# Transformer encoder layer with windowed attention, convolution branch and gated feed-forward

A Trainium2 kernel in Tile, and a series of changes to it. Each change is traced through the code, then its result is given.

The kernel computes one encoder layer for two sequences of 1024 and 256 tokens, with large matmuls done as seven block products (the `Sevens` class and `DORDER`) instead of eight. Most fp32 operands are split by `split2` into a high and a low `F32R` part, ScalarE copying the high part and VectorE subtracting for the low one, and `passes` accumulates the TensorE matmuls, mostly three per operand pair, in PSUM. For the down projection, 77 steps q (seven products of `NH` = 11 blocks) stream through rings: `hr` with eight slots for raw loads, and `wd` and `fd` with seven each for split weights and activations. `dn_next` prepares operands six steps ahead of `dn_mm`, `dn_evict` folds each finished product into the `ys` tiles, and `at_step` hangs residual and normalisation work on chosen q. The framework derives all semaphores and slot waits from the tile accesses in the order in which the code writes them.

## The inputs

The reference program's inputs, by name, type and shape:

~~~text
x_prompt: float32 [1, 1024, 1024]
x_sample: float32 [1, 256, 1024]
w_in: float32 [1, 1024, 5120]
b_in: float32 [1, 5120]
attn_rpb: float32 [1, 8, 15, 31]
sc_conv_w: float32 [1, 3, 512]
sc_conv_b: float32 [1, 512]
w_br_attn: float32 [1, 512, 1024]
w_br_conv: float32 [1, 512, 1024]
w_o: float32 [1, 1024, 1024]
b_o: float32 [1, 1024]
ln1_g: float32 [1, 1024]
ln1_b: float32 [1, 1024]
ffn_w_up: float32 [1, 1024, 5632]
ffn_b_up: float32 [1, 5632]
ffn_conv_w: float32 [1, 3, 5632]
ffn_conv_b: float32 [1, 5632]
ffn_w_down: float32 [1, 2816, 1024]
ffn_b_down: float32 [1, 1024]
ln2_g: float32 [1, 1024]
ln2_b: float32 [1, 1024]
~~~

## The kernel

This version passes the check below. Parts that the changes do not touch are left out, as marked.

~~~python
import math
from contextlib import ExitStack
import concourse.bass as bass
import concourse.tile as tile
from concourse import mybir
from concourse._compat import with_exitstack
from concourse.masks import make_identity
F32 = mybir.dt.float32
F32R = mybir.dt.float32r
BF16 = mybir.dt.bfloat16
AF = mybir.ActivationFunctionType
ALU = mybir.AluOpType
PSUM = bass.MemoryType.PSUM
DRAM = bass.MemoryType.DRAM
P = 128
D = 1024
NK = D // P
SEQS = (1024, 256)
T = sum(SEQS)
TP = SEQS[0]
NT = T // P
FFT = 22
NP = 4
ALPHA = 2.0 ** 0.25
EPS = 1e-5
QSCALE = 64 ** -0.5
BIG = 3.0e38
LAG_T, LAG_V = 5, 7
CHUNKS = ((0, 512), (512, 512), (1024, 256))
PARTS = (slice(0, TP), slice(TP, T))
V_BIN, V_BUP, V_CW, V_CB, V_SW, V_SB, V_G1, V_B1 = 0, 40, 84, 216, 260, 272, 276, 284
NV = 292
@with_exitstack
def encoder_kernel(ctx: ExitStack, tc: tile.TileContext, a: dict, y_prompt, y_sample):
    nc = tc.nc
    def pool(name, side="left", bufs=1, space=None):
        kw = {} if space is None else {"space": space}
        if space is None:
            kw["side"] = side
        return tc.alloc_tile_pool(name=name, bufs=bufs, reuse_waits="tile", **kw)
    ET = mybir.EngineType
    HALF, HT = T // 2, NT // 2
    const = pool("const")
    dram = ctx.enter_context(tc.tile_pool(name="dram", bufs=1, space=DRAM))
    def passes(out, ops, first=True, last=True):
        n = len(ops)
        for i, (l, r) in enumerate(ops):
            nc.tensor.matmul(out, lhsT=l, rhs=r, start=(first and i == 0), stop=(last and i == n - 1))
    def block_view(t, cs):
        if cs.start < TP:
            return t[:, :TP].rearrange("p (r c q) -> p c r q", r=16, c=8)[:, cs.start // P:cs.stop // P]
        return t[:, TP:T].rearrange("p (r c q) -> p c r q", r=4, c=8)
    def blocked(ap, cs):
        return ap.rearrange("p (c r q) -> p c r q", q=8, r=16 if cs.start < TP else 4)
    def diff(dst, p, q):
        nc.vector.tensor_tensor(dst, p, q, ALU.subtract)
    def split2(hi, lo, src):
        nc.scalar.copy(hi, src)
        diff(lo, src, hi.bitcast(F32))
    def split3(x, k, src):
        split2(*(o[:, k, :].rearrange("p (t c) -> p t c", c=P) for o in x), src)
    ORDER = (1, 2, 6, 7, 4, 5, 3)
    class Sevens:
        def __init__(self, seq, st, xops, uw, src, raw_tile, sum_tile, c_tile):
            self.seq, self.st, self.xops, self.uw, self.src = seq, st, xops, uw, src
            self.raw_tile, self.sum_tile, self.c_tile = raw_tile, sum_tile, c_tile
# ... lines 67 to 70 left out
        def at_slot(self, n, f):
            self.later.setdefault(n, []).append(f)
        def run_slot(self, n):
            todo = self.later.get(n, [])
            while todo:
                todo.pop(0)()
        def load(self, i, g):
            if i < self.pairs:
                self.raws[i, g] = self.raw_tile(i, g)
                nc.sync.dma_start(out=self.raws[i, g], in_=self.src(i, g))
        def blocks(self, i):
            return [self.raws[i, g][:, c * 512:(c + 1) * 512] for g in range(2) for c in range(2)]
        def sums_a(self, i):
            if i < self.pairs:
                a11, a12, a21, a22 = self.blocks(i)
                self.sums[i] = self.sum_tile(i)
                nc.gpsimd.tensor_tensor(self.sums[i], a21, a22, ALU.add)
                nc.gpsimd.tensor_tensor(a21, a11, a21, ALU.subtract)
        def weights(self, n):
# ... lines 90 to 95 left out
            wh, wl = self.wops[n] = [self.uw.tile([P, 512], F32R, tag=tag, name=tag, bufs=3) for tag in ("uh", "ul")]
# ... lines 97 to 106 left out
        def product(self, n):
            ps = self.st[n % 4 // 2].tile([P, 2, 512], F32, tag="st", name="ps_x7")
# ... lines 109 to 135 left out
    warm = vp.tile([P, 512], BF16, name="warm")
    nc.vector.memset(warm, 0.0)
    wps = pa.tile([P, 512], F32, tag="pa", name="ps_w")
    for n in range(8):
        nc.tensor.matmul(wps, lhsT=warm[:, :P], rhs=warm, start=True, stop=True)
    def pair_of(p, pl):
        return [p.tile([P, 4, HALF], F32R, name=f"x{part}{pl}") for part in "hl"]
# ... lines 143 to 145 left out
    for tag in ("uh", "ul"):
        uw.tile([P, 512], F32R, tag=tag, name=tag, bufs=3)
    def up_tile(tag, dt=F32):
        return up.tile([P, T], dt, tag=tag, name=tag, bufs={"c0": 2, "c1": 1, "o": 3, "wr": 2}[tag])
# ... lines 150 to 152 left out
    def xblock(k, h):
        return xr[k][:, h * HALF:(h + 1) * HALF].rearrange("p (t c) -> p t c", c=P)
    def load_x(k):
        raw = vp.tile([P, 512], F32, tag="raw", name="wvraw", bufs=2)
        wv[k] = [vp.tile([P, 512], F32R, name=f"wv{part}{k}") for part in "hl"]
# ... lines 158 to 168 left out
    def differ(k):
        b11, b12, b21, b22 = (xblock(k + r, h) for r in (0, 4) for h in range(2))
        diff(b12, b12, b11)
        diff(b22, b22, b12)
        diff(b11, b22, b11)
        diff(b21, b21, b22)
        split3(xops[6], k, b22)
    def v_mm(ps, t, k):
        (xh, xl), c = xops[plain[k // 4, t // HT]], slice(t % HT * P, (t % HT + 1) * P)
        passes(ps, [(xh[:, k % 4, c], wv[k][0]), (xl[:, k % 4, c], wv[k][0]), (xh[:, k % 4, c], wv[k][1])],
               first=(k == 0), last=(k == NK - 1))
    NPAIR = 18
    TILES = ([(j, 4 + j) for j in range(NP)] + [(12, 20), (13, 21), (16, 17), (14, 22), (15, 23), (18, 19)] +
# ... lines 182 to 184 left out
    pr7 = Sevens(seq, st, xops, uw, lambda i, g: a["w_in"][TILES[i][g]],
                 lambda i, g: uw.tile([P, 1024], F32, tag=f"ur{g}", name="ur", bufs=2),
                 lambda i: uw.tile([P, 512], F32, tag="us", name="us"),
                 lambda i, g: up_tile(f"c{g}"))
    v_dram = dram.tile([NT, P, 512], F32, name="v_dram")
    ps = {t: pa.tile([P, 512], F32, tag="pa", name="ps_v") for t in range(8)}
    KPAIRS = (0, 4, 1, 5, 2, 6, 3, 7)
# ... lines 192 to 200 left out
    vec = const.tile([P, NV], F32, name="vec")
    nc.sync.dma_start(out=vec, in_=a["vecs"])
    ident = const.tile([P, P], F32, name="ident")
    make_identity(nc, ident)
    def v(i):
        return vec[:, i:i + 1]
    qb = const.tile([P, NP], F32, name="qb")
# ... lines 208 to 211 left out
    t44 = const.tile([P, 2 * FFT], F32, name="t44")
    nw2 = const.tile([P, 2 * FFT], F32, name="nw2")
# ... lines 214 to 223 left out
    def wd_tile():
        return wdp.tile([P, 2, 512], F32, tag="wd", name="wd", bufs=2)
    vts = {}
    def v_out(t):
        vts[t // 2] = vts.get(t // 2) or wd_tile()
        vt = vts[t // 2][:, t % 2]
        nc.scalar.copy(vt, ps[t])
        nc.sync.dma_start(out=v_dram[t], in_=vt)
# ... lines 232 to 234 left out
    for t in range(8, NT):
        ps[t] = pa.tile([P, 512], F32, tag="pa", name="ps_v")
# ... lines 237 to 246 left out
    qk_dram = dram.tile([2 * NP, 3, 2, 64, T], F32, name="qk_dram")
    yc_dram = dram.tile([NP, P, T], F32, name="yc_dram")
    sg_dram = dram.tile([2, NK, P, T], F32, name="sg_dram")
    cvs = {}
    def shift_add(c, src, w0, w2, seqs=(0, 1)):
        for j in seqs:
            s, n = j * TP, SEQS[j]
            nc.vector.scalar_tensor_tensor(c[:, s + 1:s + n], src[:, s:s + n - 1], w0, c[:, s + 1:s + n], ALU.mult, ALU.add)
            nc.vector.scalar_tensor_tensor(c[:, s:s + n - 1], src[:, s + 1:s + n], w2, c[:, s:s + n - 1], ALU.mult, ALU.add)
    def bias(f):
        return v(V_BIN + f)
    def post_qk(j, e):
        def begin(g):
# ... lines 260 to 265 left out
            nc.scalar.copy(hi, c)
            keep(hi, ((0, 0),) if g == 0 else ((1, 0), (1, 1)))
            pr7.at_slot(e + 2 - g, lambda: low(g, c, hi))
        def low(g, c, hi):
            lo = up_tile("o", F32R)
            diff(lo, c, hi.bitcast(F32))
            keep(lo, ((0, 1),) if g == 0 else ((2, 0), (2, 1)))
        def keep(x, places):
            for m, half in places:
                for hh in range(2):
                    nc.sync.dma_start(out=qk_dram[2 * j + hh, m, half], in_=x[hh * 64:hh * 64 + 64, :].bitcast(F32))
        pr7.at_slot(e - 1, lambda: begin(1))
        pr7.at_slot(e, lambda: begin(0))
    def post_conv_in(i, ct, e):
        cu = []
        def product(part):
            u, gc = pr7.c[0][i], pr7.c[1][i]
            if part == 0:
                nc.scalar.activation(u, u, AF.Identity, bias=bias(12 + ct))
                nc.scalar.activation(gc, gc, AF.Identity, bias=bias(20 + ct))
                cu.append(up_tile("o"))
            cs = PARTS[part]
            nc.vector.tensor_tensor(block_view(cu[0], cs), blocked(gc[:, cs], cs), blocked(u[:, cs], cs), ALU.mult)
        def middle():
            cvs[ct] = up_tile("o")
            nc.scalar.activation(cvs[ct], cu[0], AF.Identity, bias=v(V_SB + ct), scale=v(V_SW + 4 + ct))
        def taps(j):
            shift_add(cvs[ct], cu[0], v(V_SW + ct), v(V_SW + 8 + ct), (j,))
        for n, f in ((0, lambda: product(0)), (1, lambda: product(1)), (1, middle), (2, lambda: taps(0)), (3, lambda: taps(1))):
            pr7.at_slot(e + n, f)
    def post_conv_out(i, ct, e):
        def begin(g):
            c = pr7.c[g][i]
            nc.scalar.activation(c, c, AF.Identity, bias=bias(16 + ct + g))
            for cs in PARTS:
                nc.vector.tensor_tensor(blocked(c[:, cs], cs), blocked(c[:, cs], cs), block_view(cvs[ct + g], cs), ALU.mult)
            nc.sync.dma_start(out=yc_dram[ct + g], in_=c)
        pr7.at_slot(e - 1, lambda: begin(1))
        pr7.at_slot(e + 1, lambda: begin(0))
    def post_gates(i, e):
        def gate(g):
            c, f = pr7.c[g][i], TILES[i][g]
            nc.scalar.activation(c, c, AF.Sigmoid, bias=bias(f))
            nc.sync.dma_start(out=sg_dram[(f - 24) // NK, (f - 24) % NK], in_=c)
        pr7.at_slot(e - 1, lambda: gate(1))
        pr7.at_slot(e, lambda: gate(0))
    NS = len(seq)
    for i, (f, _) in enumerate(TILES):
        e = pr7.pos[i, 3] + 1
        if f < NP:
# ... lines 316 to 324 left out
    for p, n in ((7, 0), (4, 1), (5, 2)):
        for k in range(4):
            src = {7: xblock(k, 0), 4: xblock(k + 4, 0), 5: xblock(k, 1)}[p]
            pr7.at_slot(n, lambda p=p, k=k, src=src: split3(xops[p], k, src))
    ycf, staged, head, vals = [], {}, {}, {}
    def yc_load(j):
        ycf.append(up_tile("o" if j < 3 else "wr"))
        nc.sync.dma_start(out=ycf[j], in_=yc_dram[j])
    def yc_split(j, cs):
        split2(yc[0][:, j, cs], yc[1][:, j, cs], ycf[j][:, cs])
    def head_load(h):
        if h >= 2 * NP:
            return
        staged[h, "m"] = tb.tile([P, 3, P], F32, tag="mm", name="mm", bufs=1)
        nc.sync.dma_start(out=staged[h, "m"], in_=a["tab_p"][h].rearrange("r q d k -> (r q) d k"))
        staged[h, "s"] = tb.tile([P, 2, 256], F32, tag="ms", name="ms", bufs=1)
        nc.sync.dma_start(out=staged[h, "s"], in_=a["tab_s"][h])
    def head_tiles(h):
        if h < 2 * NP:
            head[h] = [kqp.tile([P, T], F32R, tag=n, name=n, bufs=2) for n in ("q2", "k2", "kl")]
            for m in (1, 0, 2):
                nc.gpsimd.dma_start(out=head[h][m], in_=qk_dram[h, m].rearrange("a p t -> (a p) t"))
    def head_tables(h, step):
# ... lines 348 to 350 left out
        if step < 2:
            lo, m0 = ((P, 384), (0, 640))[step]
            t = tb.tile([P, 256], F32, tag="te", name="te", bufs=4)
            nc.gpsimd.tensor_tensor(t, mk[:, m0:m0 + 256], mf[:, lo:lo + 256], ALU.subtract)
        elif step == 2:
            t = tb.tile([P, 384], F32, tag="ti", name="ti", bufs=2)
            nc.gpsimd.tensor_tensor(t, mk[:, 0:384], mf, ALU.subtract)
        else:
            t = tb.tile([P, 2, 256], F32, tag="ts", name="ts", bufs=2)
            nc.gpsimd.tensor_tensor(t, mks, staged[h, "s"], ALU.subtract)
        staged[h, "t"] = staged.get((h, "t"), []) + [t]
        if step == 3:
            t0, t1, ti, ts = staged[h, "t"]
            head[h].append([t0] + [ti] * 6 + [t1] + [ts[:, f, :] for f in range(2)])
    def v_load(j):
        if j < NP:
            staged["v", j] = at.tile([P, NT, P], F32, tag="vf", name="vf", bufs=2)
            nc.sync.dma_start(out=staged["v", j], in_=v_dram[:, :, j * P:(j + 1) * P].rearrange("t p c -> p t c"))
    def v_split(j, part):
        if j < NP:
            if part == 0:
                vals[j] = [staged["v", j]] + [at.tile([P, NT, P], F32R, tag=tag, name=tag, bufs=2) for tag in ("vh", "vl")]
            vf, vh, vl = vals[j]
            ts = (slice(0, 5), slice(5, NT))[part]
            split2(vh[:, ts], vl[:, ts], vf[:, ts])
    PER, NU = 3 * 3 * NP, 20
    raws, wbr, mc = {}, {}, []
    def w_load(d):
        if d < 2 * NK:
            raws[d] = wsm.tile([P, 512], F32, tag="wraw", name="wraw", bufs=2)
            nc.sync.dma_start(out=raws[d], in_=a["w_brc" if d < NK else "w_bra"][d % NK])
        if d < NK:
            mc.append(ring.tile([P, T], F32, tag="m", name="mc"))
            nc.sync.dma_start(out=mc[d], in_=sg_dram[1, d])
    def w_split(d):
        if d:
            wbr[d] = [wsm.tile([P, 512], F32R, tag=tag, name=tag, bufs=2) for tag in ("wh", "wl")]
        split2(*wbr[d], raws[d])
    NH = FFT // 2
    wd_dram = dram.tile([8, NH, P, 2, 512], F32, name="wd_dram")
    w5_dram = dram.tile([NH, P, 512], F32, name="w5_dram")
    quarters = {}
    def wd_load(i):
        rows = [up_tile("o" if i > 3 and i % 2 == 0 else "wr") for r in range(2)]
        for r, t in enumerate(rows):
            nc.sync.dma_start(out=t[:, :D], in_=a["w_down"][(i + r * NH) * P:(i + r * NH + 1) * P, :])
        quarters[i] = [t[:, c * 512:(c + 1) * 512] for t in rows for c in range(2)]
    def wd_step(i, step):
        b11, b12, b21, b22 = quarters[i]
        p, src, minuend, less = ((5, b11, b12, b11), (2, b21, None, None), (3, b22, None, None), (7, b12, b22, b12),
                                 (6, b11, b22, b11), (4, b11, b21, b11))[step]
        if minuend is not None:
            diff(src, minuend, less)
        if p == 5:
            nc.sync.dma_start(out=w5_dram[i], in_=src)
        else:
            wd = wd_tile()
            split2(wd[:, 0].bitcast(F32R), wd[:, 1].bitcast(F32R), src)
            nc.sync.dma_start(out=wd_dram[p, i], in_=wd)
    for i in range(NH):
        first, gap = (14 * (i + 1) + 4, 2) if i < 4 else (73 + (i - 4) * 13 // 2, 1)
        pr7.at_slot(first - 3, lambda i=i: wd_load(i))
        for step in range(6):
            pr7.at_slot(first + step * gap, lambda i=i, step=step: wd_step(i, step))
    C0, REST = slice(0, 512), slice(512, T)
    for n, f in ((NS - 6, lambda: (yc_load(0), yc_load(1))), (NS - 5, lambda: (yc_load(2), yc_load(3)))):
        pr7.at_slot(n, f)
    for n in range(NS + 3):
# ... lines 419 to 426 left out
        if n == NS - 3:
# ... lines 428 to 436 left out
            def halves_tile(name):
                return [p.tile([P, NP, T], F32R, tag="g", name=name) for p in (gp_a, gp_b)]
            yc = halves_tile("yc")
            mk = tb.tile([P, 896], BF16, name="mk")
            mks = tb.tile([P, 2, 256], BF16, name="mks")
            head_tiles(0)
            head_load(0)
            nc.sync.dma_start(out=mk, in_=a["mask_p"])
            nc.sync.dma_start(out=mks, in_=a["mask_s"])
            wbr[0] = [wsm.tile([P, 512], F32R, tag=tag, name=tag, bufs=2) for tag in ("wh", "wl")]
            w_load(0)
            yc_split(0, C0)
            yc_split(1, C0)
        if n == NS - 2:
            yc_split(2, C0)
            yc_split(3, C0)
            yc_split(0, REST)
            for step in range(4):
                head_tables(0, step)
        if n == NS - 1:
            yc_split(1, REST)
# ... lines 458 to 472 left out
    at.tile([P, T], F32, tag="yaf", name="yaf", bufs=NP)
    v_load(0)
    at.tile([P, 1920], F32, name="spare")
    zeros = at.tile([P, 512], BF16, name="zeros")
    nc.vector.memset(zeros, 0.0)
    pending = []
    def emptied():
        while pending:
            pending.pop(0)()
    def stream():
        for d in range(NK):
# ... lines 484 to 486 left out
            for c0, cn in CHUNKS:
                cs = slice(c0, c0 + cn)
                ps = ch.tile([P, 512], F32, tag="ch", name="ps_ch")
                ops = [op for k in range(NP) for op in branch_ops(wbr[d], yc, k, cs)]
                for i, (l, r) in enumerate(ops):
                    nc.tensor.matmul(ps[:, :cn], lhsT=l, rhs=r, start=(i == 0), stop=(i == len(ops) - 1))
                    if i < len(ops) - 1:
                        yield
                emptied()
                pending.append(lambda m=m, ps=ps, cs=cs, cn=cn: nc.vector.tensor_tensor(m[:, cs], ps[:, :cn], m[:, cs], ALU.mult))
                if c0 == 0 and d + 1 < NK:
                    w_split(d + 1)
                yield
    def branch_ops(w, x, k, cs):
        (wh, wl), ks = w, slice(k * P, (k + 1) * P)
        return [(wh[:, ks], x[0][:, k, cs]), (wh[:, ks], x[1][:, k, cs]), (wl[:, ks], x[0][:, k, cs])]
    filler, filled = stream(), [0]
    def fill(n):
        for _ in range(n):
            next(filler, None)
            filled[0] += 1
    probs, turned, yas, banks = {}, {}, {}, {}
    def scores(n):
# ... lines 510 to 513 left out
        s_ps = ps_s.tile([P, 384], F32, tag="s", name="s_ps")
        cq, ck = slice(c * P, (c + 1) * P), slice(b0 * P, b1 * P)
        passes(s_ps[:, :nk], [(q2[:, cq], k2[:, ck]), (q2[:, cq], kl[:, ck])])
        st = at.tile([P, 4], F32, tag="stat", name="stat", bufs=12)
        sp = at.tile([P, 384], F32, tag="sp", name="sp", bufs=LAG_T + 3)
# ... lines 519 to 521 left out
    def exponents(n):
        sp, b0, st, nk = probs[n]
        nc.scalar.activation(sp[:, :nk], sp[:, :nk], AF.Exp, bias=st[:, 0:1], scale=-1.0, accum_out=st[:, 1:2])
    def normalise(n):
        sp, b0, st, nk = probs[n]
        nc.vector.reciprocal(st[:, 2:3], st[:, 1:2])
        nc.gpsimd.tensor_tensor(sp[:, :nk], sp[:, :nk], st[:, 2:3].to_broadcast([P, nk]), ALU.mult)
    def reached(m):
        b = m % 10
        return range(max(b - 1, 0), min(b + 2, 8)) if b < 8 else range(8, 10)
    def turn(m):
        b, qs = m % 10, reached(m)
        lone = {3: 2, 4: 0}.get(b)
        t_ps = ps_t.tile([P, 384], F32, tag="t", name="t_ps")
        for i, c in enumerate(qs):
            sp, b0 = probs[m - b + c][:2]
            nc.tensor.transpose(t_ps[:, i * P:(i + 1) * P], sp[:, (b - b0) * P:(b - b0 + 1) * P], ident)
        i0, i1 = (0, len(qs)) if lone is None else (0, 2) if lone else (1, 3)
        cs = slice(i0 * P, i1 * P)
        ph = at.tile([P, 384], F32R, tag="ph", name="ph", bufs=3)
        pl = at.tile([P, 384], F32R, tag="pl", name="pl", bufs=3)
# ... lines 543 to 545 left out
        if lone is not None:
            pt = at.tile([P, P], F32, tag="pt", name="pt", bufs=1)
            nc.vector.tensor_copy(pt, t_ps[:, lone * P:(lone + 1) * P])
        turned[m] = ph, pl, pt, lone, i0, i1
    def outputs(m):
# ... lines 551 to 554 left out
        def place(i, n):
            c = qs[i]
            return banks[c // 4][:, c % 4 * P:(c % 4 + n) * P]
        if b in (0, 3, 8):
            bank = ps_o.tile([P, 512], F32, tag="o", name="o_ps")
# ... lines 560 to 566 left out
        if b == 0 and hh == 0:
            yas[j] = at.tile([P, T], F32, tag="yaf", name="yaf", bufs=NP)
# ... lines 569 to 575 left out
    def ya_split(j, cs):
        split2(ya[0][:, j, cs], ya[1][:, j, cs], yas[j][:, cs])
# ... lines 578 to 631 left out
    def x_tile(name):
        return xqa.tile([P, 4, HALF], F32R, tag="x", name=name, bufs=8)
# ... lines 634 to 637 left out
    def gates_in(d):
        if d < NK:
            merged[d] = [tmp.tile([P, T], F32, tag="ga", name="ga"), None]
            nc.sync.dma_start(out=merged[d][0], in_=sg_dram[0, d])
    def wo_load(n):
        half, kk = divmod(n, 4)
        src = a["w_o"][kk * 256:(kk + 1) * 256, half * 512:(half + 1) * 512].rearrange("(k p) c -> p k c", p=P)
        woraws[n] = wpool.tile([P, 2, 512], F32, tag="wraw", name="woraw", bufs=2)
        nc.sync.dma_start(out=woraws[n], in_=src)
    def wo_split(n, eng):
        half, kk = divmod(n, 4)
        if half == 0:
            wh, wl = (ring.tile([P, 2, 512], F32R, tag="m", name=n) for n in ("woh", "wol"))
        elif kk == 0:
            wh, wl = (wpool.tile([P, 2, 512], F32R, tag="wl", name=n, bufs=2) for n in ("woh", "wol"))
        else:
            wh, wl = (wx.tile([P, 2, 512], F32R, name=f"{n}{kk}") for n in ("woh", "wol"))
# ... lines 655 to 657 left out
    def bra(d, cs, ps, ks, first, last):
        passes(ps, [op for k in ks for op in branch_ops(wbr[NK + d], ya, k, cs)], first=first, last=last)
    def merge(d, cs, ps):
        ga, mf = merged[d]
        nc.vector.tensor_tensor(ga[:, cs], ps, ga[:, cs], ALU.mult)
        eng = nc.vector if d == NK - 1 else nc.gpsimd
        eng.tensor_tensor(block_view(mf, cs), blocked(ga[:, cs], cs), blocked(mc[d][:, cs], cs), ALU.add)
    def merge_end(d):
        mf = merged[d][1]
        for c0, c1 in ((0, HALF), (HALF, TP), (TP, T)):
            h, o = c0 // HALF, c0 // HALF * HALF
            split2(*(x[:, d % 4, c0 - o:c1 - o] for x in mx[h][d // 4]), mf[:, c0:c1])
    def bank():
        return cc.tile([P, 512], F32, tag="cc", name="ps_ch")
# ... lines 672 to 683 left out
    for d in range(NK):
        merged[d][1] = tmp.tile([P, T], F32, tag="mf", name="mf")
# ... lines 686 to 710 left out
    yh = [p.tile([P, HT, D], F32, tag="g", name=n) for p, n in ((gp_a, "ya1"), (gp_b, "yb1"))]
    t7 = pool("t7", "right")
    wx = pool("wx", "right")
    bo = t7.tile([P, D], F32, name="bo")
    nc.scalar.dma_start(out=bo, in_=a["b_o"].to_broadcast([P, D]))
    x1_dram = dram.tile([NT, P, D], F32, name="x1_dram")
    h_dram = dram.tile([FFT, P, T], F32, name="h_dram")
    stats = [const.tile([P, 2, 6], F32, name=f"st{t}") for t in range(NT)]
    def yrow(t):
        return yh[t // HT][:, t % HT, :]
    def x_rows(t, cs):
        src, t0 = (a["x_prompt"], t) if t < 8 else (a["x_sample"], t - 8)
        return src[t0 * P:(t0 + 1) * P, cs]
    def lns_tile():
        return const.tile([P, 8], F32, tag="lns", name="lns", bufs=3)
    def ln_var(t, s):
        nc.vector.bn_aggr(s[:, 0:2], stats[t])
        nc.vector.tensor_scalar(s[:, 2:3], s[:, 1:2], EPS, None, ALU.add)
        nc.scalar.activation(s[:, 3:4], s[:, 2:3], AF.Sqrt)
    def ln_end(t, s, dst):
        mu, ve, r, e = s[:, 0:1], s[:, 2:3], s[:, 3:4], s[:, 4:5]
        nc.vector.reciprocal(r, r)
# ... lines 733 to 738 left out
    KORDER = (0, 4, 1, 5, 2, 6, 3, 7)
    def x1_step(k, t0, t1, rows=None):
        cn = (t1 - t0) * P
        pz = sm.tile([P, 512], F32, tag="sm", name="pz")
# ... lines 743 to 747 left out
    def wo_mm(ps, w, t, k):
        (wh, wl), (mh, ml) = w[k // 2], mx[t // HT][k // 4]
        c = slice(t % HT * P, (t % HT + 1) * P)
        passes(ps, [(mh[:, k % 4, c], wh[:, k % 2, :]), (ml[:, k % 4, c], wh[:, k % 2, :]), (mh[:, k % 4, c], wl[:, k % 2, :])],
               first=(k == 0), last=(k == NK - 1))
    xops = {}
    def xsplit(p, k, src):
        split3(xops[p], k, src)
    B = {(r, c): [yh[c][:, :, (4 * r + k) * P:(4 * r + k + 1) * P] for k in range(4)] for r in range(2) for c in range(2)}
# ... lines 757 to 760 left out
    early = [sm.tile([P, 512], F32, tag="sm", name="ps_o") for t in range(2)]
# ... lines 762 to 765 left out
    for t, half in [(0, 0), (1, 0), (0, 1), (1, 1)] + [(t, half) for t in range(2, NT) for half in range(2)]:
        cs = slice(half * 512, (half + 1) * 512)
        xb = t7.tile([P, 512], F32, tag="xb", name="xb", bufs=2)
# ... lines 769 to 772 left out
        else:
            ps = big.tile([P, 512], F32, tag="big", name="ps_o")
# ... lines 775 to 778 left out
        if t == 9 and half == 0:
            for k in range(4):
                diff(B[0, 1][k][:, 0:3, :], B[0, 1][k][:, 0:3, :], B[0, 0][k][:, 0:3, :])
        if t == NT - 1 and half == 1:
            break
# ... lines 784 to 804 left out
    first_raws = xqb.tile([P, 4 * HALF], F32, tag="x5h", name="ur")
    xops[5] = [None, xqb.tile([P, 4, HALF], F32R, name="xl5")]
    xops[4] = [xqb.tile([P, 4, HALF], F32R, name=f"x{part}4") for part in "hl"]
    t2 = xqb.tile([P, 4, HALF], F32, tag="x3h", name="t2")
    spare = xqb.tile([P, 4 * HALF], F32, tag="x3l", name="spare")
# ... lines 810 to 812 left out
    def raw_tile(i, g):
        return (first_raws[:, i * 1024:(i + 1) * 1024] if i < 2 and g == 0 else
                uw.tile([P, 1024], F32, tag=f"ur{g}", name="ur", bufs=2))
    def sum_tile(i):
        return spare[:, D + i * 512:D + (i + 1) * 512] if i < 2 else uw.tile([P, 512], F32, tag="us", name="us")
    def c_tile(i, g):
        if g == 0 and i == FFT - 1:
            return last_c
        return (uw, up)[g].tile([P, T], F32, tag="c", name="c", bufs=2)
# ... lines 822 to 826 left out
    def conv(i, g):
        f, c = i + g * FFT, (c1, c2)[g].pop(i)
        w0, w2 = cw[0][:, f:f + 1], cw[2][:, f:f + 1]
        o = obuf[:, (2 * i + g) % 4, :] if i < FFT - 2 else up.tile([P, T], F32, tag="o", name="o", bufs=2)
        nc.scalar.activation(o, c, AF.Identity, bias=beff[:, f:f + 1], scale=cw[1][:, f:f + 1])
        def taps(s, n):
            nc.vector.scalar_tensor_tensor(o[:, s + 1:s + n], c[:, s:s + n - 1], w0, o[:, s + 1:s + n], ALU.mult, ALU.add)
            nc.vector.scalar_tensor_tensor(o[:, s:s + n - 1], c[:, s + 1:s + n], w2, o[:, s:s + n - 1], ALU.mult, ALU.add)
        def ends():
            taps(TP, T - TP)
            e0, e2 = o[:, 0:T:TP], o[:, TP - 1:T:T - TP]
            nc.vector.tensor_scalar(e0, e0, nw0[:, f:f + 1], None, ALU.add)
            nc.vector.tensor_scalar(e2, e2, nw2[:, f:f + 1], None, ALU.add)
        return o, lambda: taps(0, TP), ends
    def gated(i, o, u):
        nc.scalar.activation(o, o, AF.Gelu_apprx_tanh)
        nc.gpsimd.tensor_tensor(o, o, u, ALU.mult)
        nc.sync.dma_start(out=h_dram[i], in_=o)
    def value_conv(i, e):
        u, body, ends = conv(i, 1)
        at_slot(e, body)
        at_slot(e, lambda: gate_conv(i, e, u))
        at_slot(e + 1, ends)
    def gate_conv(i, e, u):
        o, body, ends = conv(i, 0)
        at_slot(e + 1, body)
        at_slot(e + 2, ends)
        at_slot(e + 2, lambda: gated(i, o, u))
    def first_conv():
        (o, body, ends), (u, u_body, u_ends) = conv(0, 0), conv(0, 1)
        for n, f in ((13, body), (14, ends), (14, u_body), (15, u_ends), (15, lambda: gated(0, o, u))):
            at_slot(n, f)
# ... lines 859 to 863 left out
    def t2_of(k):
        return t2[:, k, :].rearrange("p (t c) -> p t c", c=P)
    def differ(p, k):
        if p == 6:
            diff(B[0, 1][k][:, 3:5, :], B[0, 1][k][:, 3:5, :], B[0, 0][k][:, 3:5, :])
            diff(t2_of(k), B[1, 1][k], B[0, 1][k])
        elif p == 7:
            diff(B[0, 0][k], t2_of(k), B[0, 0][k])
        elif p == 4:
            diff(B[1, 0][k], B[1, 0][k], t2_of(k))
    def form(p, part):
        src = {6: t2_of, 7: lambda k: B[0, 0][k], 4: lambda k: B[1, 0][k], 5: lambda k: B[0, 1][k], 3: lambda k: B[1, 1][k]}[p]
        if part == 0 and p == 5:
            xops[5][0] = xqb.tile([P, 4, HALF], F32R, tag="x5h", name="xh5")
        if part == 0 and p == 3:
            xops[3] = [xqb.tile([P, 4, HALF], F32R, tag=f"x3{c}", name=f"x{c}3") for c in "hl"]
        for f, k in (((differ, 0), (differ, 1), (xsplit, 0), (differ, 2), (xsplit, 1)), ((differ, 3), (xsplit, 2), (xsplit, 3)))[part]:
            f(p, k, *([src(k)] if f is xsplit else []))
    for j, p in enumerate((6, 7, 4, 5, 3)):
        for part in range(2):
            at_slot(2 * j + 1 + part, lambda p=p, part=part: form(p, part))
    DORDER = (1, 7, 5, 6, 4, 2, 3)
    ND, WLOOK = 7 * NH, 6
    a11, hraws, wraws, hs, ws, ahead = {}, {}, {}, {}, {}, [0, 0]
    def ring_tile(tag):
        shape, dt, bufs = {"hr": ([P, HALF], F32, 8), "wd": ([P, 2, 512], F32R, 7), "fd": ([P, 2, HALF], F32R, 7)}[tag]
        return dwa.tile(shape, dt, tag=tag, name=tag, bufs=bufs)
    def kept(k):
        a11[k] = a11.get(k) if k in a11 else dwa.tile([P, HALF], F32, name=f"a11_{k}")
        return a11[k]
    def dn_load(q):
        p, k = DORDER[q // NH], q % NH
        if p in (1, 5):
            wraws[q] = ring_tile("hr")[:, :512]
            nc.sync.dma_start(out=wraws[q], in_=a["w_down"][k * P:(k + 1) * P, :512] if p == 1 else w5_dram[k])
        part = {1: (0, 0), 7: (0, 1), 5: (1, 1), 4: (1, 1), 2: (1, 0)}.get(p)
        if part:
            hraws[q] = kept(k) if p == 1 else dsum[:, k, :] if p == 7 else ring_tile("hr")
            nc.sync.dma_start(out=hraws[q], in_=h_dram[k + part[0] * NH][:, part[1] * HALF:(part[1] + 1) * HALF])
    def dn_loads(q):
        while ahead[0] < ND and ahead[0] <= q + (3 if DORDER[ahead[0] // NH] == 5 else 5):
            dn_load(ahead[0])
            ahead[0] += 1
    def dn_weights(q):
        if q < ND and DORDER[q // NH] not in (1, 5):
            ws[q] = ring_tile("wd")
            nc.gpsimd.dma_start(out=ws[q], in_=wd_dram[DORDER[q // NH], q % NH])
    def dn_prep(q):
        p, k = DORDER[q // NH], q % NH
        raw, s = hraws.pop(q, None), dsum[:, k, :]
        if p == 7:
            raw = ring_tile("hr")
            diff(raw, a11[k], s)
        if p == 5:
            nc.vector.tensor_tensor(s, s, raw, ALU.add)
        if p == 6:
            diff(s, s, a11[k])
        if p in (1, 5):
            ws[q] = ring_tile("wd")
            split2(ws[q][:, 0], ws[q][:, 1], wraws.pop(q))
        hs[q] = ring_tile("fd")
        split2(hs[q][:, 0], hs[q][:, 1], s if p in (5, 6, 3) else raw)
        if p == 2:
            diff(s, raw, s)
        dn_loads(q)
    def dn_next():
        if ahead[1] < ND:
            dn_prep(ahead[1])
            ahead[1] += 1
    for g in range(2):
        for i in range(2):
            up_load(i, g)
    up_weights(0)
    nc.vector.tensor_tensor(yrow(t)[:, cs], ps, yrow(t)[:, cs], ALU.add)
    nc.vector.bn_stats(stats[t][:, half, :], yrow(t)[:, cs])
# ... lines 939 to 943 left out
    for n in range(NS + 3):
# ... lines 945 to 947 left out
        if n == 1:
# ... lines 949 to 951 left out
            sm.release()
            st.append(pool("st1", bufs=2, space=PSUM))
        if n == 13:
            obuf = gp_b.tile([P, 4, T], F32, tag="g", name="o4")
        if n == pos[FFT - 1, 1]:
            dnraw = gp_b.tile([P, HT, D], F32, tag="g", name="dnraw")
# ... lines 958 to 965 left out
        if n == NS - 3:
# ... lines 967 to 975 left out
            for tag in ("wd", "fd"):
                ring_tile(tag)
            for k in range(3, NH):
                kept(k)
            dsum = dwa.tile([P, NH, HALF], F32, name="dsum")
            dn_loads(0)
        if NS - 3 < n <= NS:
            dn_next()
        if n == NS:
            dn_next()
        run_slot(n)
        if n > NS:
            dn_next()
    up.release()
    for p in reversed(st):
        p.release()
    dp = pool("dp", bufs=8, space=PSUM)
    dy = pool("dy", "right")
    gr, br = dnraw[:, 3, :], dnraw[:, 4, :]
    g2, b2 = gr, br
    ys = [dy.tile([P, D], F32, name=f"y{t}") for t in range(NT)]
    ss = [dy.tile([P, 8], F32, name=f"ss{t}") for t in range(NT)]
    zs, rest = {}, {}
    L, R = slice(0, 512), slice(512, D)
    def z_tile(name):
        return dy.tile([P, D], F32, tag="z", name=name, bufs=5)
    def row_load(dst, n):
        nc.scalar.dma_start(out=dst, in_=a[n].to_broadcast([P, D]))
    def residual(dst, c):
        nc.vector.tensor_tensor(dst, dst, gr[:, c], ALU.mult)
        nc.vector.tensor_tensor(dst, dst, br[:, c], ALU.add)
    def add(dst, p, q):
        nc.vector.tensor_tensor(dst, p, q, ALU.add)
    def add_sum(t, half, q):
        cs = (L, R)[half]
        if t < HT - 1 or t >= HT:
            nc.vector.tensor_tensor_reduce(out=ys[t][:, cs], in0=ys[t][:, cs], in1=q, scale=1.0, scalar=0.0,
                                           op0=ALU.add, op1=ALU.add, accum_out=ss[t][:, 6 + half:7 + half])
        else:
            add(ys[t][:, cs], ys[t][:, cs], q)
            nc.vector.bn_stats(stats[t][:, half, :], ys[t][:, cs])
    def dn_mm(ps, q, t, first, last):
        (fh, fl), wt, ts_ = (hs[q][:, 0], hs[q][:, 1]), ws[q], slice(t * P, (t + 1) * P)
        passes(ps, [(fh[:, ts_], wt[:, 0]), (fl[:, ts_], wt[:, 0]), (fh[:, ts_], wt[:, 1])], first=first, last=last)
    def dn_evict(p, t, ps):
        (c11, c12), (c21, c22) = ((ys[u][:, L], ys[u][:, R]) for u in (t, t + HT))
        if p in (1, 7, 5):
            nc.scalar.copy({1: c12, 7: c21, 5: c22}[p], ps)
        if p == 1:
            add(c11, c11, ps)
        if p == 6:
            add(c12, c12, ps)
        if p == 4:
            add_sum(t + HT, 0, ps)
        if p in (2, 3):
            add_sum(t, int(p == 3), ps)
    beside = {}
    def at_step(n, f):
        beside.setdefault(n, []).append(f)
    def rows_in():
        bd = z_tile("bd")
        for dst, name in ((gr, "ln1_g"), (br, "ln1_b"), (bd, "b_down")):
            row_load(dst, name)
        rest["bd"] = bd
    def rows_scaled():
        nc.vector.tensor_scalar(gr, gr, ALPHA, None, ALU.mult)
        nc.vector.scalar_tensor_tensor(br, br, ALPHA, rest["bd"], ALU.mult, ALU.add)
    def left_in(t):
        nc.sync.dma_start(out=ys[t][:, L], in_=x1_dram[t][:, L])
    def right_in(t):
        rest[t] = dnraw[:, 0:3, :].rearrange("p a b -> p (a b)")[:, t * 512:(t + 1) * 512]
        nc.sync.dma_start(out=rest[t], in_=x1_dram[t][:, R])
    def row_in(t):
        rest[t] = z_tile("yr")
        nc.sync.dma_start(out=rest[t], in_=x1_dram[t])
    def sums(t, part):
        (c11, c12), (c21, c22) = ((ys[u][:, L], ys[u][:, R]) for u in (t, t + HT))
        if part == 0:
            add(c21, c21, c12)
            add(c12, c12, c22)
        elif part == 1:
            add(c22, c22, c21)
            add(c21, c21, rest[t + HT][:, L])
            add_sum(t + HT, 1, rest[t + HT][:, R])
        else:
            add(c12, c12, rest[t])
    def second_norm(t, part):
        if part == 0:
            zs[t] = z_tile("z")
            mean(t)
        else:
            var(ss[t])
            for _ in rstd(ss[t]):
                pass
            finish(t, slice(0, CUT))
            finish_pool(t, slice(CUT, D))
            store(t, slice(0, D))
    at_step(0, rows_in)
    at_step(4, rows_scaled)
    at_step(40, lambda: (row_load(g2, "ln2_g"), row_load(b2, "ln2_b")))
    for t in range(HT):
        u = t + HT
        for n, f in ((2 + t, lambda t=t: left_in(t)), (6 + t, lambda t=t: residual(ys[t][:, L], L)),
                     (12 + 2 * t, lambda u=u: row_in(u)), (16 + 2 * t, lambda u=u: residual(rest[u], slice(0, D))),
                     (26 + 2 * t, lambda t=t: right_in(t)), (30 + 2 * t, lambda t=t: residual(rest[t], R)),
                     (44 + 2 * t, lambda t=t: sums(t, 0)), (45 + 2 * t, lambda t=t: sums(t, 1)),
                     (55 + 2 * t, lambda t=t: sums(t, 2)),
                     (56 + 3 * t, lambda u=u: second_norm(u, 0)), (58 + 3 * t, lambda u=u: second_norm(u, 1))):
            at_step(n, f)
    def centre(t, c, eng):
        if eng is nc.vector:
            eng.scalar_tensor_tensor(zs[t][:, c], ys[t][:, c], ss[t][:, 0:1], g2[:, c], ALU.subtract, ALU.mult)
        else:
            nc.scalar.activation(zs[t][:, c], ys[t][:, c], AF.Identity, bias=ss[t][:, 5:6])
            eng.tensor_tensor(zs[t][:, c], zs[t][:, c], g2[:, c], ALU.mult)
    def finish(t, c):
        nc.vector.scalar_tensor_tensor(zs[t][:, c], zs[t][:, c], ss[t][:, 3:4], b2[:, c], ALU.mult, ALU.add)
    def finish_pool(t, c):
        nc.scalar.activation(zs[t][:, c], zs[t][:, c], AF.Identity, scale=ss[t][:, 3:4])
        nc.gpsimd.tensor_tensor(zs[t][:, c], zs[t][:, c], b2[:, c], ALU.add)
    def store(t, c):
        dst, t0 = (y_prompt, t) if t < 8 else (y_sample, t - 8)
        nc.sync.dma_start(out=dst[t0 * P:(t0 + 1) * P, c], in_=zs[t][:, c])
    def mean(t):
        s = ss[t]
        nc.vector.tensor_scalar(s[:, 0:1], s[:, 6:7], s[:, 7:8], 1.0 / D, ALU.add, ALU.mult)
        nc.vector.tensor_scalar(s[:, 5:6], s[:, 0:1], -1.0, None, ALU.mult)
        nc.scalar.activation(zs[t], ys[t], AF.Square, bias=s[:, 5:6], accum_out=s[:, 1:2])
        centre(t, slice(0, D), nc.gpsimd)
    def var(s):
        nc.vector.tensor_scalar(s[:, 2:3], s[:, 1:2], 1.0 / D, EPS, ALU.mult, ALU.add)
        nc.scalar.activation(s[:, 3:4], s[:, 2:3], AF.Sqrt)
    def rstd(s):
        ve, r, e = s[:, 2:3], s[:, 3:4], s[:, 4:5]
        yield nc.vector.reciprocal(r, r)
        yield nc.vector.tensor_scalar(e, r, r, ve, ALU.mult, ALU.mult)
        yield nc.vector.tensor_scalar(e, e, -0.5, 1.5, ALU.mult, ALU.add)
        yield nc.vector.tensor_tensor(r, r, e, ALU.mult)
    CUT = 768
    def token(t, ps):
        end = t == HT - 1
        zs[t] = z_tile("z")
        if t > 0:
            var(ss[t - 1])
        if t > 1:
            finish(t - 2, slice(0, CUT))
            store(t - 2, slice(0, D))
        chain = rstd(ss[t - 1]) if t > 0 else iter(())
        if end:
            for _ in chain:
                pass
        dn_evict(3, t, ps)
        next(chain, None)
        if not end:
            mean(t)
        for _ in chain:
            pass
        if 0 < t < HT - 1:
            finish_pool(t - 1, slice(CUT, D))
    DEEP = 6
    banks = [dp.tile([P, 512], F32, tag="dn", name="ps_dn") for m in range(8)]
    for n, p in enumerate(DORDER):
        ps = [banks[(5 * n + t + 4) % 8] for t in range(HT)]
        tail = DEEP if p == 3 else 0
        for k in range(NH - tail):
            q = n * NH + k
            for t in range(HT):
                dn_mm(ps[t], q, t, k == 0, k == NH - 1)
            dn_next()
            dn_weights(q + WLOOK)
            for f in beside.get(q, ()):
                f()
        for t in range(HT):
            if tail:
                for k in range(NH - tail, NH):
                    dn_mm(ps[t], n * NH + k, t, False, k == NH - 1)
                token(t, ps[t])
            else:
                dn_evict(p, t, ps[t])
    s = ss[t]
    nc.vector.bn_aggr(s[:, 0:2], stats[t])
# ... lines 1157 to 1177 left out
def _masks():
    import numpy as np
    import ml_dtypes
    def col_ok(q, k):
        s = np.clip(q - 8, 0, 48)
        return (k >= s) & (k < s + 16)
    def win(c, b0, b1):
        q = 8 * c + np.arange(8)
        k = 8 * np.arange(b0, b1)[:, None] + np.arange(8)
        return col_ok(q[:, None, None], k)
# ... lines 1188 to 1190 left out
    for c, b0, b1 in ((1, 0, 3), (0, 0, 2), (7, 6, 8)):
        ok = row[:, None, None, :, None] & win(c, b0, b1)[None, :, :, None, :]
        parts.append(np.where(ok, 0.0, BIG).reshape(P, -1))
    ms = np.full((4, 4, 8, 2, 8, 4, 8), BIG)
    for f in range(2):
# ... lines 1196 to 1202 left out
def kernel(**inputs):
# ... lines 1204 to 1208 left out
    def cols(x):
        return x.reshape(-1, P).T
    vecs = np.concatenate([
        cols(i["b_in"][0]), cols(i["ffn_b_up"][0]),
        *(cols(i["ffn_conv_w"][0, t]) for t in range(3)), cols(i["ffn_conv_b"][0]),
        *(cols(i["sc_conv_w"][0, t]) for t in range(3)), cols(i["sc_conv_b"][0]),
        cols(i["ln1_g"][0]), cols(i["ln1_b"][0])], axis=1)
    def blocks(x):
        return x.reshape(-1, 8, 8, D).transpose(1, 0, 2, 3).reshape(-1, D)
    def wtiles(w, nk):
        return w.reshape(nk, P, -1, P).transpose(2, 1, 0, 3).reshape(-1, P, nk * P)
# ... lines 1220 to 1228 left out
    arrays = {
# ... lines 1230 to 1238 left out
        "w_down": i["ffn_w_down"][0],
        "b_o": i["b_o"], "b_down": i["ffn_b_down"],
        "ln1_g": i["ln1_g"], "ln1_b": i["ln1_b"], "ln2_g": i["ln2_g"], "ln2_b": i["ln2_b"],
        "tab_p": tab[:, 15 - rows[:, None] + rows].transpose(0, 1, 3, 5, 2, 4).reshape(8, 16, 8, 3, P),
        "tab_s": tab_s.reshape(8, P, 2, 256),
# ... lines 1244 to 1247 left out
    aps = {k: nc.dram_tensor(f"in_{k}", x.shape, mybir.dt.from_np(x.dtype), kind="ExternalInput").ap()
           for k, x in arrays.items()}
    outs = [nc.dram_tensor(f"out_{n}", (s, D), F32, kind="ExternalOutput").ap() for n, s in enumerate(SEQS)]
# ... lines 1251 to 1255 left out
~~~

## The check

Each version is built for the chip and then run in the instruction-level simulator with its race detector on. The run must end, and the outputs must be finite and agree with the reference within bounds. A version can fail by a data race (a PSUM bank conflict among them), a semaphore race, a deadlock, NaN or inf, wrong values, a read of memory that it has not written, or a refusal by the build. The simulator fills memory that was never written with NaN and refuses most reads of bytes that still belong to an earlier tile. Tile gives a tile its slot at its first write; tiles of one tag take their slots in the order in which the code first writes them, while other ready work may be reordered; a deadlock over slots is found when the kernel is built.

## Change 1, to the kernel above

~~~diff
--- before.py
+++ after.py
@@ -908,7 +908,7 @@
         if q < ND and DORDER[q // NH] not in (1, 5):
             ws[q] = ring_tile("wd")
             nc.gpsimd.dma_start(out=ws[q], in_=wd_dram[DORDER[q // NH], q % NH])
-    def dn_prep(q):
+    def dn_high(q):
         p, k = DORDER[q // NH], q % NH
         raw, s = hraws.pop(q, None), dsum[:, k, :]
         if p == 7:
@@ -918,18 +918,27 @@
             nc.vector.tensor_tensor(s, s, raw, ALU.add)
         if p == 6:
             diff(s, s, a11[k])
+        src = s if p in (5, 6, 3) else raw
         if p in (1, 5):
             ws[q] = ring_tile("wd")
-            split2(ws[q][:, 0], ws[q][:, 1], wraws.pop(q))
+            nc.scalar.copy(ws[q][:, 0], wraws[q])
         hs[q] = ring_tile("fd")
-        split2(hs[q][:, 0], hs[q][:, 1], s if p in (5, 6, 3) else raw)
+        nc.scalar.copy(hs[q][:, 0], src)
+        low[q] = src
+        dn_loads(q)
+    def dn_low(q):
+        p, src = DORDER[q // NH], low.pop(q)
+        if p in (1, 5):
+            diff(ws[q][:, 1], wraws.pop(q), ws[q][:, 0].bitcast(F32))
+        diff(hs[q][:, 1], src, hs[q][:, 0].bitcast(F32))
         if p == 2:
-            diff(s, raw, s)
-        dn_loads(q)
+            diff(dsum[:, q % NH, :], src, dsum[:, q % NH, :])
+    low = {}
     def dn_next():
-        if ahead[1] < ND:
-            dn_prep(ahead[1])
-            ahead[1] += 1
+        for n, f in enumerate((dn_high, dn_low)):
+            if 0 <= ahead[1] - n < ND:
+                f(ahead[1] - n)
+        ahead[1] += 1
     for g in range(2):
         for i in range(2):
             up_load(i, g)
@@ -1079,8 +1088,9 @@
                      (12 + 2 * t, lambda u=u: row_in(u)), (16 + 2 * t, lambda u=u: residual(rest[u], slice(0, D))),
                      (26 + 2 * t, lambda t=t: right_in(t)), (30 + 2 * t, lambda t=t: residual(rest[t], R)),
                      (44 + 2 * t, lambda t=t: sums(t, 0)), (45 + 2 * t, lambda t=t: sums(t, 1)),
-                     (55 + 2 * t, lambda t=t: sums(t, 2)),
-                     (56 + 3 * t, lambda u=u: second_norm(u, 0)), (58 + 3 * t, lambda u=u: second_norm(u, 1))):
+                     (56 + 2 * t, lambda t=t: sums(t, 2)),
+                     ((55, 58, 61, 66, 69)[t], lambda u=u: second_norm(u, 0)),
+                     ((57, 60, 63, 68, 70)[t], lambda u=u: second_norm(u, 1))):
             at_step(n, f)
     def centre(t, c, eng):
         if eng is nc.vector:
~~~

The change splits `dn_prep` into `dn_high` and `dn_low`, has each `dn_next` run `dn_low` one index behind `dn_high`, and moves some `sums` and `second_norm` steps. Two things are to be checked: whether the `hr` tiles, now kept until `dn_low`, free their slots in time for `dn_loads`, and whether the `dn_next` calls write `hs[q][:, 1]` for every `q` before `dn_mm` reads it.

The tag `hr` has eight slots. The tightest stretch is product 5, q = 22 to 32, with two `hr` tiles per q and loads three ahead. When `dn_high(q)` calls `dn_loads(q)`, `hraws[q]` has had its last read in the add into `s`. One tile of q - 1 and `wraws[q]` still wait for `dn_low`, and q + 1 to q + 3 hold six. That is 8 of 8, and each slot's previous reader stands earlier in the code, so the slots suffice.

`dn_next` call m, counted from 0, runs `dn_high(m)` and `dn_low(m - 1)`. The slot loop makes six calls: three for `NS - 3 < n <= NS`, one for `n == NS`, two for `n > NS`. The product loop makes 6 * 11 + 5 = 71, because product 3 stops at `NH - tail`. Calls m = 0 to 76 reach `dn_high(76)` but only `dn_low(75)`.

The tail then runs `dn_mm` for q = 76, whose pass `(fl[:, ts_], wt[:, 0])` reads `hs[76][:, 1]`. That half was never written, so its bytes still belong to an earlier `fd` tile of the seven-slot ring.

Verdict: it reads memory that it has not written, or goes out of bounds.

Result: the version read memory that it had not written, or went out of bounds.

~~~text
RuntimeError: Attempt to read data for sbuf tensor fd_16163 (id: 1787) accessed memory that's potentially conflicting with
  - fd_15984 (line 890, id: 1771)
~~~

## Change 2, to the kernel above

~~~diff
--- before.py
+++ after.py
@@ -1019,12 +1019,17 @@
         passes(ps, [(fh[:, ts_], wt[:, 0]), (fl[:, ts_], wt[:, 0]), (fh[:, ts_], wt[:, 1])], first=first, last=last)
     def dn_evict(p, t, ps):
         (c11, c12), (c21, c22) = ((ys[u][:, L], ys[u][:, R]) for u in (t, t + HT))
-        if p in (1, 7, 5):
-            nc.scalar.copy({1: c12, 7: c21, 5: c22}[p], ps)
         if p == 1:
+            nc.scalar.copy(c12, ps)
             add(c11, c11, ps)
+        if p == 5:
+            nc.scalar.copy(c22, ps)
         if p == 6:
             add(c12, c12, ps)
+        if p == 7:
+            add(c21, c12, ps)
+            add(c12, c12, c22)
+            add(c22, c22, c21)
         if p == 4:
             add_sum(t + HT, 0, ps)
         if p in (2, 3):
~~~

The change makes `dn_evict` combine `c12`, `c21` and `c22` directly when it evicts product 7, in place of the plain copy into `c21`, and leaves `sums` and its steps as they were. Two things are to be checked: whether `c22` holds product 5 when the `p == 7` branch reads it, and whether each product enters `ys` exactly once across `dn_evict` and `sums`.

`DORDER` is `(1, 7, 5, 6, 4, 2, 3)`. Product 7 is therefore evicted after q = 21 and product 5 after q = 32. `c22` is `ys[u][:, R]` with u = t + 5, and the one statement that fills it without reading it first is `nc.scalar.copy(c22, ps)` under `if p == 5`; `left_in` fills only the left halves of `ys[0]` to `ys[4]`.

At t = 0 of product 7, `add(c21, c12, ps)` makes the first write into `ys[5]`, in its left half, and so gives that tile its slot. The next line, `add(c12, c12, c22)`, reads the right half eleven q before product 5 arrives. Those bytes still belong to a tile that held the space earlier, and on a chip their stale contents would enter `c12`.

`sums` is a second fault. `sums(t, 0)` still runs `add(c21, c21, c12)`, although `c21` already holds product 1 from the new branch, so product 1 would enter twice. Its first step is q = 44, so the read of `c22` after q = 21 is met first.

Verdict: it reads memory that it has not written, or goes out of bounds.

Result: the version read memory that it had not written, or went out of bounds.

~~~text
RuntimeError: Attempt to read data for sbuf tensor y5_14362 (id: 1566) accessed memory that's potentially conflicting with
  - c_13841 (line 821, id: 1497)
~~~

## Change 3, to the kernel above

~~~diff
--- before.py
+++ after.py
@@ -908,7 +908,7 @@
         if q < ND and DORDER[q // NH] not in (1, 5):
             ws[q] = ring_tile("wd")
             nc.gpsimd.dma_start(out=ws[q], in_=wd_dram[DORDER[q // NH], q % NH])
-    def dn_prep(q):
+    def dn_high(q):
         p, k = DORDER[q // NH], q % NH
         raw, s = hraws.pop(q, None), dsum[:, k, :]
         if p == 7:
@@ -918,18 +918,27 @@
             nc.vector.tensor_tensor(s, s, raw, ALU.add)
         if p == 6:
             diff(s, s, a11[k])
+        src = s if p in (5, 6, 3) else raw
         if p in (1, 5):
             ws[q] = ring_tile("wd")
-            split2(ws[q][:, 0], ws[q][:, 1], wraws.pop(q))
+            nc.scalar.copy(ws[q][:, 0], wraws[q])
         hs[q] = ring_tile("fd")
-        split2(hs[q][:, 0], hs[q][:, 1], s if p in (5, 6, 3) else raw)
+        nc.scalar.copy(hs[q][:, 0], src)
+        low[q] = src
+        dn_loads(q)
+    def dn_low(q):
+        p, src = DORDER[q // NH], low.pop(q)
+        if p in (1, 5):
+            diff(ws[q][:, 1], wraws.pop(q), ws[q][:, 0].bitcast(F32))
+        diff(hs[q][:, 1], src, hs[q][:, 0].bitcast(F32))
         if p == 2:
-            diff(s, raw, s)
-        dn_loads(q)
+            diff(dsum[:, q % NH, :], src, dsum[:, q % NH, :])
+    low = {}
     def dn_next():
-        if ahead[1] < ND:
-            dn_prep(ahead[1])
-            ahead[1] += 1
+        for n, f in enumerate((dn_high, dn_low)):
+            if 0 <= ahead[1] - n < ND:
+                f(ahead[1] - n)
+        ahead[1] += 1
     for g in range(2):
         for i in range(2):
             up_load(i, g)
@@ -1079,8 +1088,9 @@
                      (12 + 2 * t, lambda u=u: row_in(u)), (16 + 2 * t, lambda u=u: residual(rest[u], slice(0, D))),
                      (26 + 2 * t, lambda t=t: right_in(t)), (30 + 2 * t, lambda t=t: residual(rest[t], R)),
                      (44 + 2 * t, lambda t=t: sums(t, 0)), (45 + 2 * t, lambda t=t: sums(t, 1)),
-                     (55 + 2 * t, lambda t=t: sums(t, 2)),
-                     (56 + 3 * t, lambda u=u: second_norm(u, 0)), (58 + 3 * t, lambda u=u: second_norm(u, 1))):
+                     (56 + 2 * t, lambda t=t: sums(t, 2)),
+                     ((55, 58, 61, 66, 69)[t], lambda u=u: second_norm(u, 0)),
+                     ((57, 60, 63, 68, 70)[t], lambda u=u: second_norm(u, 1))):
             at_step(n, f)
     def centre(t, c, eng):
         if eng is nc.vector:
@@ -1147,6 +1157,7 @@
                 f()
         for t in range(HT):
             if tail:
+                dn_next()
                 for k in range(NH - tail, NH):
                     dn_mm(ps[t], n * NH + k, t, False, k == NH - 1)
                 token(t, ps[t])
~~~

The change splits `dn_prep` into `dn_high` and a `dn_low` one call behind, moves some `sums` and `second_norm` steps, and calls `dn_next` before each token's tail matmuls. Two things are to be checked: whether `dn_low` writes the last `hs[q][:, 1]` before `dn_mm` reads it, and whether the `hr` tiles, kept until `dn_low`, free their slots without a deadlock against `dn_loads`.

`dn_next` call m, counted from 0, runs `dn_high(m)` and `dn_low(m - 1)`. Six calls precede the product loop, so iteration q runs `dn_low(q + 5)`, five iterations ahead of `dn_mm` for that index. Iteration 70 makes call 76, which ends with `dn_low(75)`. In the tail, t = 0 makes call 77: `dn_high` is out of range, and `dn_low(76)` writes `hs[76][:, 1]` above the matmuls of q = 71 to 76. Calls 78 to 81 do nothing.

`hr` has eight slots. Products 1, 4 and 2 hold one tile each for q - 1 to q + 5, which is seven. In product 5, `hraws[q]` is finished by the add, so one tile of q - 1, `wraws[q]` and six loaded tiles make eight. At q = 21 two `raw` tiles and six loads also make eight. Every slot's previous reader stands earlier in the code, so no circle forms. The `dsum` update of product 2 moves into `dn_low(q)`, still ten calls before `dn_high(q + 11)` reads that block for product 3.

`second_norm(u, 0)` starts at step 55, after product 4's eviction and `sums(t, 1)` at 45 to 53. The last step in the new lists is 70, which the loop still reaches.

Verdict: it passes the check.

Result: the version passed the check.
